# A change to a kernel

A Trainium2 kernel in raw Bass. Each change is traced through the code before it is run; then its result is given, and at the end why.

## The inputs

From the reference program:

~~~python
D_MODEL = 2048
BATCH = 1
SEQ = 256
DEPTH = 1
D_MIX = D_MODEL
D_LRU = D_MIX // 2
D_RWKV = D_MIX - D_LRU
LRU_HEADS = 8
LRU_HEAD_DIM = D_LRU // LRU_HEADS
CONV_WIDTH = 4
LRU_C = 8.0
RWKV_HEAD_DIM = 64
RWKV_HEADS = D_RWKV // RWKV_HEAD_DIM
DECAY_LORA = 64
AAA_LORA = 64
GATE_LORA = 160
RWKV_COLS = 3 * D_RWKV + DECAY_LORA + AAA_LORA + GATE_LORA
IN_COLS = 2 * D_LRU + RWKV_COLS
PEER_HEADS = 8
PEER_NKEYS = 128
PEER_EXPERTS = PEER_NKEYS * PEER_NKEYS
PEER_DQ = 256
PEER_DHALF = PEER_DQ // 2
PEER_TOPK = 16
PEER_BLOCK = 128
NORM_EPS = 1e-6
GN_EPS = 64e-5
kernel_name = "hybrid_rglru_rwkv7_peer"
~~~

The reference program's inputs, by name, type and shape:

~~~text
x: float32 [1, 256, 2048]
norm1_g: float32 [1, 2048]
w_in: float32 [1, 2048, 5408]
conv_w: float32 [1, 4, 1024]
conv_b: float32 [1, 1024]
lru_wa: float32 [1, 8, 128, 128]
lru_ba: float32 [1, 1024]
lru_wi: float32 [1, 8, 128, 128]
lru_bi: float32 [1, 1024]
lru_lambda: float32 [1, 1024]
rwkv_mu: float32 [1, 3360]
rwkv_w0: float32 [1, 1024]
rwkv_w2: float32 [1, 64, 1024]
rwkv_a0: float32 [1, 1024]
rwkv_a2: float32 [1, 64, 1024]
rwkv_g2: float32 [1, 160, 1024]
rwkv_k_k: float32 [1, 1024]
rwkv_k_a: float32 [1, 1024]
rwkv_r_k: float32 [1, 16, 64]
rwkv_lnx_w: float32 [1, 1024]
rwkv_lnx_b: float32 [1, 1024]
w_out: float32 [1, 2048, 2048]
norm2_g: float32 [1, 2048]
peer_wq: float32 [1, 2048, 2048]
peer_keys: float32 [1, 8, 2, 128, 128]
peer_u: float32 [1, 16384, 2048]
peer_v: float32 [1, 16384, 2048]
normf_g: float32 [2048]
~~~

## The kernel

This version passes the check below. Parts that the changes do not touch are left out, as marked.

~~~python
from contextlib import ExitStack
import numpy as np
import concourse.bass as bass
from concourse import mybir
F32 = mybir.dt.float32
F32R = mybir.dt.float32r
U32 = mybir.dt.uint32
BF16 = mybir.dt.bfloat16
ALU = mybir.AluOpType
ACT = mybir.ActivationFunctionType
AX_X = mybir.AxisListType.X
P = 128
# ... lines 13 to 16 left out
PIECE = 1024
# ... lines 18 to 21 left out
CHUNK = 64
# ... lines 23 to 66 left out
V_CUTS = (0, 512, 1024, DD, D)
# ... lines 68 to 73 left out
V_RAWS, V_HIS = 4, 3
# ... lines 75 to 87 left out
RWKV_JOBS += ["r0", "yc0", "st0", "sa0", "r1", "st1", "sa1", "r2", "yc1", "st2", "sa2", "r3", "sa3"]
RWKV_JOBS += ["yt"]
def psum_plan():
# ... lines 91 to 94 left out
    for g in range(GROUPS):
        for t in MARKS[g]:
            names.append(("tile", t, t % 2))
        for job in RWKV_JOBS:
# ... lines 99 to 101 left out
            if job in ("r0", "r2"):
# ... lines 103 to 118 left out
    for name, i, bank in names:
# ... lines 120 to 125 left out
    for (name, i), (bank, _) in PLAN.items():
# ... lines 127 to 129 left out
    return out
FULLS = full_counts()
def hybrid_layer_kernel(nc, a, out):
    ctx = ExitStack()
    with ctx:
        sems = {}
        def sem(name):
            if name not in sems:
                sems[name] = ctx.enter_context(nc.semaphore(name))
            return sems[name]
        base = [16512]
        def at(name, shape, dt, offset):
            return nc.alloc_sbuf_tensor_at(name, shape, dt, offset=offset)
        def place(name, shape, dt=F32):
            size = 4 * int(np.prod(shape[1:]))
            t = at(name, shape, dt, base[0])
            base[0] += (size + 31) // 32 * 32
            return t
        raw_at = base[0]
        raw = [place(f"raw{i}", [P, PIECE]) for i in range(NR)]
        lo = [at(f"lo{i}", [P, PIECE], F32R, raw_at + 4 * PIECE * i) for i in range(NR)]
        hi = [place(f"hi{i}", [P, PIECE], F32R) for i in range(NR)]
        hT_at = base[0]
        hT = place("hT", [P, 2, KC, SEQ], F32R)
        hT_hi, hT_lo = hT[:, 0], hT[:, 1]
        cols_at = base[0]
        cols = place("cols", [P, NCOL])
        ident = place("ident", [P, P])
        iota = place("iota", [P, P])
        scal = place("scal", [P, 64])
        idx_at = base[0]
        idxT = place("idxT", [P, 3, SEQ])
        xpad = at("xpad", [P, SEQ + 3], F32, idx_at + 1024)
        diag = [at(f"diag{i}", [P, P], F32, idx_at + o) for i, o in enumerate((448, 2080))]
        mshift_at = base[0]
        mshift = [place(f"mshift{i}", [P, 1 + SEQ]) for i in range(2)]
        ARENA = (base[0] + 31) // 32 * 32
        ARENA_F = 32768
        end = ARENA + 4 * ARENA_F
        identb = at("identb", [P, P], BF16, end)
        assert end + 256 <= nc.sbuf_usable_end, (end, nc.sbuf_usable_end)
        def ar(name, first, shape, dt=F32):
            assert first + int(np.prod(shape[1:])) * (2 if dt == BF16 else 4) // 4 <= ARENA_F, name
            return at(name, shape, dt, ARENA + 4 * first)
        Zq = ar("Zq", 0, [P, N_QUAD, SEQ, 4])
        f = [0]
        def nx(name, shape, dt=F32):
            t = ar(name, f[0], shape, dt)
            f[0] += int(np.prod(shape[1:]))
            return t
        blk_t = nx("blk", [P, P])
        blk = blk_t[:, :]
        masks = nx("masks", [P, N_MASK - 1, CHUNK])
        mU, m0, m0T = masks[:, 0:2], masks[:, 2], masks[:, 3]
        idc = nx("idc", [P, CHUNK])
        idcb = nx("idcb", [P, CHUNK], BF16)
        d0scan = nx("d0scan", [P, 8 * 65])
        wa2 = nx("wa2", [P, D_LRU])
        g2 = nx("g2", [P, 2, D_LRU])
        wai = nx("wai", [P, 2, CT, P])
        xc = nx("xc", [P, CT, SEQ])
        gate = nx("gate", [P, CT, SEQ])
        yR_hi = nx("yR_hi", [P, CT, SEQ], F32R)
        yR_lo = nx("yR_lo", [P, CT, SEQ], F32R)
        rkv = [nx(f"rkv{i}", [P, 3, 2, SEQ]) for i in range(2)]
        lora = nx("lora", [P, 3, SEQ])
        group_at = f[0]
        w65 = nx("w65", [P, 8, 65])
        aT = nx("aT", [P, 2, SEQ])
        inv_at = f[0]
        iP = nx("iP", [P, 2, SEQ])
        kk = nx("kk", [P, 2, SEQ])
        k2 = nx("k2", [P, 2, SEQ])
        bb = nx("bb", [P, 2, SEQ])
        sq = nx("sq", [P, 2, SEQ])
        gT = nx("gT", [P, 2, SEQ])
        P65 = nx("P65", [P, 8, 65])
        ARt = nx("ARt", [P, 2, 2, SEQ])
        ym_at = f[0]
        bt = nx("bt", [P, 2, SEQ])
        kt = nx("kt", [P, 2, SEQ])
        rk = nx("rk", [P, 2, SEQ])
        bon = nx("bon", [P, 2, SEQ])
        Vt = nx("Vt", [P, 2, NT2, P])
        Bt = nx("Bt", [P, 2, NT2, P])
# ... lines 215 to 221 stand in the diff
        TT = ar("TT", inv_at + 512, [P, 8, CHUNK])
# ... lines 223 to 229 stand in the diff
        x_sb = ar("x_sb", group_at, [P, NT2, D])
        x_sq = ar("x_sq", group_at + 4096, [P, NT2, D])
        yL_hi = ar("yL_hi", group_at, [P, CT, SEQ], F32R)
        yL_lo = ar("yL_lo", group_at + 2048, [P, CT, SEQ], F32R)
        lr = ar("lr", group_at + 4096, [P, CT, SEQ])
        li = ar("li", group_at + 6144, [P, CT, SEQ])
        la = ar("la", group_at + 8192, [P, CT, SEQ])
        lt = ar("lt", group_at + 10240, [P, CT, SEQ])
        x2 = ar("x2", 0, [P, NT2, D])
        x2_sq = ar("x2_sq", 4096, [P, 8, 512])
        keysT = ar("keysT", 20480, [P, 2 * HEADS, NKEY])
        TK = TOPK_TILE * SEQ
        qT = [ar(f"qT{i}", TK + i * SEQ, [P, SEQ]) for i in range(2)]
        tk_s = ar("tk_s", TK + 512, [P, P])
        tk_cand = ar("tk_cand", TK + 640, [P, TOPK, TOPK])
        tk_cand2 = ar("tk_cand2", TK + 896, [P, TOPK * TOPK])
        tk_sv = ar("tk_sv", TK + 1152, [P, 2, TOPK])
        tk_si = ar("tk_si", TK + 1184, [P, 2, TOPK], U32)
        tk_pos = ar("tk_pos", TK + 1216, [P, TOPK], U32)
        tk_ab = ar("tk_ab", TK + 1232, [P, 2, TOPK], U32)
        sif = ar("sif", TK + 1280, [P, NT2, 2, HEADS, TOPK])
        abf = ar("abf", TK + 1792, [P, NT2, 2, HEADS, TOPK])
        best = ar("best", TK + 2304, [P, NT2, HEADS, TOPK])
        sel = ar("sel", TK + 2560, [P, NT2, 3, HEADS * TOPK])
        sm = ar("sm", TK + 3328, [P, NT2, HEADS])
        sub = ar("sub", TK + 4096, [P, NT2, 2 * HEADS, P])
        oneh = ar("oneh", TK + 4096, [P, HEADS * TOPK, TOPK])
        jrow = ar("jrow", TK + 3584, [P, NT2, PICKS], BF16)
        rowf = ar("rowf", TK + 3712, [P, NT2, PICKS])
        row_ids = at("row_ids", [P, NT2, PICKS], U32, mshift_at)
        wgt = at("wgt", [P, SEQ], F32, mshift_at + 1024)
        vraw = [at(f"vraw{i}", [P, DD], F32, raw_at + 4 * DD * i) for i in range(V_RAWS)]
        vlo = [at(f"vlo{i}", [P, DD], F32R, raw_at + 4 * DD * i) for i in range(V_RAWS)]
        vhi = [at(f"vhi{i}", [P, DD], F32R, raw_at + 24576 + 4 * DD * i) for i in range(V_HIS)]
        oneJ = [at(f"oneJ{i}", [P, TOK4, P], F32, raw_at + 43008 + 2048 * i) for i in range(N_ONEJ)]
        oneG = [at(f"oneG{i}", [P, TOK4, P], F32, raw_at + 51200 + 2048 * i) for i in range(2)]
# ... lines 266 to 283 left out
        sums = ar("sums", 0, [P, NT2, DS])
# ... lines 285 to 287 left out
        ps = ctx.enter_context(nc.psum_tensor("ps", [P, 8, 512], F32))
# ... lines 289 to 329 left out
        def bank(name, i):
            return ps[:, PLAN[name, i][0]]
# ... lines 332 to 343 left out
        def wait_read(eng, name, i):
            b, n = PLAN[name, i]
            eng.wait_ge(free[b], n + 1)
# ... lines 347 to 356 left out
        def _(sync):
# ... lines 358 to 418 left out
            for q in range(4):
                part = slice((q % 2) * PIECE, (q % 2 + 1) * PIECE)
                sync.wait_ge(sem("y_done"), q + 1)
                sync.dma_start(outv[:, q // 2, part], xr[:, q // 2, part]).then_inc(sem("out_sent"), 16)
            sync.wait_ge(sem("out_sent"), 64)
        @block.gpsimd
        def _(pool):
            pool.dma_start(ident[:, :], a["consts"][:, 0:P]).then_inc(sem("ident_in"), 16)
# ... lines 427 to 432 left out
            pool.dma_start(blk, a["consts"][:, 2 * P:3 * P]).then_inc(sem("blk_in"), 16)
            for q in range(2):
                rows = slice(CHUNK * q, CHUNK * q + CHUNK)
                pool.dma_start(masks[rows, :, :], a["consts"][rows, 3 * P:m_end].rearrange(
                    "p (m q) -> p m q", q=P)[:, :, rows]).then_inc(sem(f"masks_in{q}"), 16)
# ... lines 438 to 473 left out
            def scaled(g):
# ... lines 475 to 478 left out
                nc.gpsimd.tensor_tensor(
                    oneG[g % 2][:, :, :], one_i(g)[:, :, :],
                    wgt[:, TOK4 * g:TOK4 * g + TOK4].unsqueeze(2).broadcast_to([P, TOK4, P]),
# ... lines 482 to 520 left out
        def _(act):
# ... lines 522 to 533 left out
            def squares(x, sq_out, cuts, wait_sum):
                for q, (t, j) in enumerate(SUM_ORDER):
                    wait_sum(q, t, j)
                    first, end = cuts[j], cuts[j + 1]
                    nc.scalar.activation(sq_out[:, q, 0:end - first], x[:, t, first:end], ACT.Square,
# ... lines 539 to 591 left out
            for g in range(GROUPS):
# ... lines 593 to 599 left out
                for c in range(2):
                    ins = nc.scalar.activation(
                        w65[:, 4 * c:4 * c + 4, 1:65],
                        bank("zw", g)[:, c * SEQ:(c + 1) * SEQ].rearrange("p (k t) -> p k t", t=CHUNK),
# ... lines 604 to 614 left out
                nc.scalar.activation(iP[:, :, :].rearrange("p c (k t) -> p (c k) t", t=CHUNK),
                                     P65[:, :, 1:65], ACT.Exp, scale=0.5 * EXPM).then_inc(
                    sem("ip_done"), 1)
                act.wait_ge(sem("ip_done"), g + 1)
                nc.scalar.activation(P65[:, :, :], P65[:, :, :], ACT.Exp, scale=-0.5 * EXPM).then_inc(
# ... lines 620 to 626 left out
                for name, dst in (("vt", Vt), ("bt", Bt), ("kt", Kt)):
# ... lines 628 to 631 left out
                for lv in range(1, 6):
                    for half in range(2):
                        for name, dst in (("t", Tm), ("tt", TT)):
# ... lines 635 to 638 left out
                            nc.scalar.activation(
                                dst[:, 4 * half:4 * half + 4].rearrange("p a b -> p (a b)"),
                                bank(job, g)[:, 0:4 * CHUNK], ACT.Copy).then_inc(freed(job, g), 1)
                for c in range(4):
                    rows = slice(64 * (c % 2), 64 * (c % 2) + 64)
                    wait_full(act, f"r{c}", g)
                    nc.scalar.activation(Rm[rows, :, :].rearrange("p a b -> p (a b)"),
                                         bank(f"r{c}", g)[rows, 0:256], ACT.Copy).then_inc(
# ... lines 647 to 778 left out
            def act_hi(q, part=slice(0, 4)):
                if q >= 2:
                    act.wait_ge(mm_done, 2 * T_V + 8 * (q - 1))
                nc.scalar.activation(
                    a_hi[q % 2][:, part, :].rearrange("p k (g t) -> p k g t", t=TOK4),
                    Zq[:, q].rearrange("p t k -> p (t k)").rearrange(
                        "p (g k t) -> p k g t", k=4, t=TOK4)[:, part], ACT.Copy).then_inc(
# ... lines 786 to 793 left out
            for k in range(2 * V_HIS, 2 * N_V):
                v_hi(k)
                done = k - 2 * V_HIS
                if done % 8 == 7 and done // 8 + 2 < N_QUAD:
                    act_hi(done // 8 + 2)
# ... lines 799 to 802 left out
        def _(dve):
            chain = [0]
            V = nc.vector
            def link(ins):
                chain[0] += 1
                ins.then_inc(sem("dve_chain"), 1)
                dve.wait_ge(sem("dve_chain"), chain[0])
# ... lines 810 to 819 left out
            def ts(o, i, s1, s2, op0, op1=None):
                return V.tensor_scalar(o, i, s1, s2, op0, op1) if op1 is not None else \
                    V.tensor_scalar(o, i, s1, None, op0)
            def stt(o, i0, s, i1, op0, op1):
                return V.scalar_tensor_tensor(out=o, in0=i0, scalar=s, in1=i1, op0=op0, op1=op1)
            def diagonals(i):
                dve.wait_ge(sem("sd_done"), i + 1)
                link(V.reciprocal(rs, sd))
                for t in range(NT2):
                    ts(diag[t][:, :], ident[:, :], rs[:, t:t + 1], None, ALU.mult).then_inc(
# ... lines 830 to 856 left out
            for dst, name in ((hw0, "w0"), (ha0, "a0"), (hba, "ba"), (hbi, "bi")):
                ts(dst, colr(name), 0.5, None, ALU.mult)
            ts(omu, colr("mu"), -1.0, 1.0, ALU.mult, ALU.add)
            link(ts(oka, colr("k_a"), -1.0, 1.0, ALU.mult, ALU.add))
            link(ts(sp[5], colr("lam"), -1.0, None, ALU.mult))
            mark(V.tensor_tensor(sp[0], colr("lam"), sp[5], ALU.max), "lam_abs", 1)
            dve.wait_ge(sem("lam_exp"), 1)
            mark(ts(sp[2], sp[1], 1.0, None, ALU.add), "lam_u", 1)
            link(ts(sp[4], sp[2], -1.0, None, ALU.add))
# ... lines 866 to 871 left out
            link(ts(psp, sp[4], 4.0, None, ALU.mult))
            link(ts(nsp, sp[4], -4.0, None, ALU.mult))
            V.tensor_copy(identb[:, :], ident[:, :])
            for q in range(2):
                rows = slice(CHUNK * q, CHUNK * q + CHUNK)
                V.tensor_copy(idc[rows, :], ident[rows, rows])
                ins = V.tensor_copy(idcb[rows, :], ident[rows, rows])
# ... lines 879 to 882 left out
            def result(t):
                kind, c = ORDER[t]
                if kind == "xb":
                    wait_read(dve, "tile", t)
                    link(ts(xc[:, c], xpad[:, 3:3 + SEQ], col("conv_w", 3 * CT + c), col("conv_b", c),
# ... lines 888 to 904 left out
            for t in range(9):
                tile(t)
                if t == 4:
                    dve.wait_ge(sem("lora_act"), 2)
                    mark(ts(lora[:, 1:3], lora[:, 1:3], 0.5, 0.5, ALU.mult, ALU.add), "lora_done", 1)
            def unit_rows(g, t):
# ... lines 911 to 913 left out
                link(V.tensor_tensor(yd, yd, gsd[:, t].unsqueeze(2).broadcast_to([P, 4, 64]),
# ... lines 915 to 919 left out
            for g in range(GROUPS):
# ... lines 921 to 929 left out
                for c in range(2):
                    link(ts(kk[:, c], K[:, c], cg("k_k", c), None, ALU.mult))
                mark(V.tensor_tensor(sq[:, :, :], kk[:, :, :], kk[:, :, :], ALU.mult), "sq_done", g + 1)
                wait_read(dve, "zw", g)
                link(ts(w65[:, :, 1:65], w65[:, :, 1:65], 1.0, None, ALU.add))
                mark(V.tensor_tensor_scan(P65[:, :, :].rearrange("p a b -> p (a b)"), d0scan[:, :],
# ... lines 936 to 939 left out
                link(ts(kn[:, :], kn[:, :], 1e-12, None, ALU.max))
                link(V.reciprocal(kn[:, :], kn[:, :]))
                mark(V.tensor_copy(sq[:, :, :].rearrange("p c (k i) -> p (c k) i", i=64),
                                   kn[:, :].unsqueeze(2).broadcast_to([P, 8, 64])), "kn_done", g + 1)
                wait_read(dve, "za", g)
                link(ts(aT[:, :, :], aT[:, :, :], 0.5, 0.5, ALU.mult, ALU.add))
                for c in range(2):
                    link(ts(k2[:, c], aT[:, c], cg("k_a", c), oka[:, 2 * g + c:2 * g + c + 1],
# ... lines 948 to 962 left out
                link(stt(ARt[:, 0].rearrange("p c (k t) -> p (c k) t", t=CHUNK),
                         kk[:, :, :].rearrange("p c (k t) -> p (c k) t", t=CHUNK), -1.0,
                         P65[:, :, 0:64], ALU.mult, ALU.mult))
                mark(V.tensor_tensor(ARt[:, 1].rearrange("p c (k t) -> p (c k) t", t=CHUNK),
                                     R.rearrange("p c (k t) -> p (c k) t", t=CHUNK),
                                     P65[:, :, 1:65], ALU.mult), "ar_done", g + 1)
# ... lines 969 to 971 left out
                                       Vv.rearrange("p c t -> p (c t)"), ALU.mult), "bsum", g)
                def mask_b(mask, n):
                    return mask.unsqueeze(1).broadcast_to([P, n, CHUNK])
                def masked(job, dst):
                    return V.tensor_tensor(
                        dst, bank(job, g).rearrange("p (n w q) -> p n w q", n=4, w=2),
                        mU.unsqueeze(1).broadcast_to([P, 4, 2, CHUNK]), ALU.mult)
                for par in range(2):
                    mine = slice(4 * par, 4 * par + 4)
                    wait_full(dve, f"m1_{par}", g)
                    V.tensor_tensor(TT[:, mine, :], bank(f"m1_{par}", g).rearrange(
                        "p (n w q) -> p n w q", n=4, w=2)[:, :, 0], mask_b(m0T, 4), ALU.mult)
                    out_of(masked(f"m1_{par}", L1[:, mine]), f"m1_{par}", g)
                    wait_full(dve, f"m3_{par}", g)
                    out_of(V.tensor_tensor(
                        Tm[:, mine, :], bank(f"m3_{par}", g)[:, 0:4 * CHUNK].rearrange(
                            "p (n q) -> p n q", n=4), mask_b(m0, 4), ALU.mult), f"m3_{par}", g)
                    V.tensor_tensor(Tm[:, mine, :], Tm[:, mine, :], mask_b(idc[:, :], 4), ALU.add)
                    mark(V.tensor_tensor(TT[:, mine, :], TT[:, mine, :], mask_b(idc[:, :], 4), ALU.add),
                         "first_inverse", 2 * g + par + 1)
                for par in range(2):
                    wait_full(dve, f"m2_{par}", g)
                    out_of(masked(f"m2_{par}", L2[:, 4 * par:4 * par + 4]), f"m2_{par}", g)
                mid = marks.pop(0)
                for lv in range(1, 6):
                    for half in range(2):
                        job = f"y{lv}_{half}"
                        wait_full(dve, job, g)
                        out_of(V.tensor_tensor(Ym[:, 4 * half:4 * half + 4],
                                               bank(job, g)[:, 0:4 * CHUNK].rearrange(
                                                   "p (a q) -> p a q", a=4),
                                               mask_b(masks[:, 3 + lv], 4), ALU.mult), job, g)
                    if lv < 3:
                        lo_piece(2 * mid + 1 + lv)
                    if lv == 3:
# ... lines 1007 to 1025 stand in the diff
                        wait_full(dve, f"yc{t}", g)
                        yp = bank(f"yc{t}", g)[:, 0:256].rearrange("p (h i) -> p h i", h=4)
                        yd = y_tm[:, t].rearrange("p c (h i) -> p (c h) i", h=2)
                        link(V.tensor_reduce(gsum[:, t], yp, AX_X, ALU.add))
                        out_of(stt(yd, gsum[:, t].unsqueeze(2).broadcast_to([P, 4, 64]), -1.0 / 64, yp,
                                   ALU.mult, ALU.add), f"yc{t}", g)
                        link(V.tensor_tensor(ysq[:, :, :], yd, yd, ALU.mult))
                        mark(V.tensor_reduce(gvar[:, t], ysq[:, :, :], AX_X, ALU.add),
                             "gvar_done", 2 * g + t + 1)
                    m(6 + c)
                    if c == 2:
                        unit_rows(g, 0)
                unit_rows(g, 1)
                dve.sem_inc(sem("y_rows_done"), 1)
                wait_full(dve, "yt", g)
                for c in range(2):
                    ins = ts(yT[:, c], bank("yt", g)[:, c * SEQ:(c + 1) * SEQ], cg("lnw", c),
                             cg("lnb", c), ALU.mult, ALU.add)
                out_of(ins, "yt", g)
                link(V.tensor_tensor(yT[:, :, :], yT[:, :, :], bon[:, :, :], ALU.add))
                mark(V.tensor_tensor(yT[:, :, :], yT[:, :, :], gT[:, :, :], ALU.mult), "y_f32", g + 1)
                dve.wait_ge(sem("yR_hi"), g + 1)
                mark(V.tensor_tensor(yR_lo[:, 2 * g:2 * g + 2, :], yT[:, :, :],
                                     yR_hi[:, 2 * g:2 * g + 2, :].bitcast(F32), ALU.subtract),
                     "yR_lo", g + 1)
            result(N_IN - 1)
            def lo_out(first, last):
                for n in range(first, last + 1):
                    lo_piece(2 * T_OUT + n)
            lo_out(2, 3)
            wait_read(dve, "lru", CT - 1)
            link(stt(li[:, :, :], li[:, :, :], 1.0, xc[:, :, :], ALU.add, ALU.mult))
            lo_out(4, 4)
            dve.wait_ge(sem("lt_done"), 1)
            dve.wait_ge(sem("la_done"), 1)
            link(V.tensor_tensor(lr[:, :, :], la[:, :, :], la[:, :, :], ALU.mult))
# ... lines 1062 to 1102 left out
            def head_steps(h, t):
# ... lines 1104 to 1106 left out
                def sums():
                    link(V.tensor_copy(sif[:, t, :, h, :], tk_si[:, :, :]))
                    link(V.tensor_tensor(
                        tk_cand[:, :, :], tk_sv[:, 0].unsqueeze(2).broadcast_to([P, TOPK, TOPK]),
                        tk_sv[:, 1].unsqueeze(1).broadcast_to([P, TOPK, TOPK]), ALU.add))
                def places():
                    link(ts(tk_ab[:, 0], tk_pos[:, :], 4, None, ALU.logical_shift_right))
                    link(ts(tk_ab[:, 1], tk_pos[:, :], 15, None, ALU.bitwise_and))
# ... lines 1115 to 1131 left out
            for t in range(NT2):
                steps.append(lambda t=t: link(V.tensor_copy(sm[:, t], best[:, t, :, 0])))
                steps.append(lambda t=t: link(V.tensor_tensor(
                    best[:, t], best[:, t], sm[:, t].unsqueeze(2).broadcast_to([P, HEADS, TOPK]),
                    ALU.subtract)))
            steps.append(lambda: dve.sem_inc(sem("best_sub"), 1))
            for t in range(NT2):
                for p in range(2):
                    def one_hot(t=t, p=p):
                        link(V.tensor_tensor(
                            oneh[:, :, :],
                            abf[:, t, p].rearrange("p h k -> p (h k)").unsqueeze(2).broadcast_to(
                                [P, HEADS * TOPK, TOPK]),
                            iota[:, 0:TOPK].unsqueeze(1).broadcast_to([P, HEADS * TOPK, TOPK]),
                            ALU.is_equal))
                    def keys(t=t, p=p):
                        o4 = oneh[:, :, :].rearrange("p (h k) a -> p h k a", h=HEADS)
                        link(V.tensor_tensor(
                            o4, o4, sif[:, t, p].unsqueeze(2).broadcast_to([P, HEADS, TOPK, TOPK]),
# ... lines 1151 to 1160 left out
            def softmax():
                dve.wait_ge(sem("best_exp"), 1)
                for t in range(NT2):
                    link(V.tensor_reduce(sm[:, t], best[:, t], AX_X, ALU.add))
                    link(V.reciprocal(sm[:, t], sm[:, t]))
                    link(V.tensor_tensor(
                        sel[:, t, 2].rearrange("p (h k) -> p h k", h=HEADS), best[:, t],
                        sm[:, t].unsqueeze(2).broadcast_to([P, HEADS, TOPK]), ALU.mult))
# ... lines 1169 to 1181 left out
            link(V.tensor_tensor_reduce(out=tk_s[:, :], in0=ident[:, :], in1=iota[:, :], scale=1.0,
                                        scalar=0.0, op0=ALU.mult, op1=ALU.add, accum_out=p_number))
            link(ts(minus_p, p_number, -1.0, None, ALU.mult))
            V.memset(one_c, 1.0).then_inc(sem("p_made"), 1)
            def one_hots(g):
                tok = slice(TOK4 * g, TOK4 * g + TOK4)
                for made, out_name, q, n in ((madeJ, "oneJ", 1, 3), (madeI, "oneI", 0, 2)):
                    if g >= n:
                        dve.wait_ge(sem(f"{out_name}_out{g % n}"), 16 * (g // n))
                    V.tensor_tensor(
                        made[g % n][:, :, :], idxT[:, q, tok].unsqueeze(2).broadcast_to([P, TOK4, P]),
                        iota[:, :].unsqueeze(1).broadcast_to([P, TOK4, P]), ALU.is_equal).then_inc(
# ... lines 1194 to 1213 left out
            def one_hot_jt(g):
# ... lines 1215 to 1219 left out
                ts(one_jt(g)[:, :, :], cast_tokens(g), p_number, None, ALU.is_equal).then_inc(
# ... lines 1221 to 1233 left out
            for s in range(N_TOK4 + S_LAG):
# ... lines 1235 to 1238 left out
                if s % 4 == 2 and 6 <= s <= N_TOK4 + 2:
                    b = (s - 6) // 4
                    dve.wait_ge(sem("gelu_done"), b + 1)
                    part = slice(16 * b, 16 * b + 16)
                    V.tensor_tensor(wgt[:, part], wgt[:, part], idxT[:, 2, part], ALU.mult).then_inc(
# ... lines 1244 to 1248 left out
            def act_lo(q, part=slice(0, 4), step=0):
                dve.wait_ge(sem("ahi_done"), step + 1 if q == 0 else 4 + q)
                V.tensor_tensor(
                    a_lo[q % 2][:, part, :].rearrange("p k (g t) -> p k g t", t=TOK4),
                    Zq[:, q].rearrange("p t k -> p (t k)").rearrange(
                        "p (g k t) -> p k g t", k=4, t=TOK4)[:, part],
                    a_hi[q % 2][:, part, :].bitcast(F32).rearrange("p k (g t) -> p k g t", t=TOK4),
# ... lines 1256 to 1267 left out
            for k in range(2 * V_HIS, 2 * N_V):
                v_lo(k)
                done = k - 2 * V_HIS
                if done % 8 == 7 and done // 8 + 2 < N_QUAD:
                    act_lo(done // 8 + 2)
                picked(done)
# ... lines 1274 to 1286 left out
            for q in range(4):
                part = slice((q % 2) * PIECE, (q % 2 + 1) * PIECE)
                stt(xr[:, q // 2, part], xr[:, q // 2, part], rs[:, q // 2:q // 2 + 1], gf[:, part],
                    ALU.mult, ALU.mult).then_inc(sem("y_done"), 1)
        @block.tensor
        def _(pe):
            def mm(o, lhsT, rhs, start, stop):
                return nc.tensor.matmul(o, lhsT, rhs, start=start, stop=stop, skip_group_check=True)
            def project(n, o, turning=None):
                half = n % 2
                for k in range(8):
# ... lines 1298 to 1301 left out
                    mm(o, wh, hT_hi[:, kc], half == 0 and k == 0, False)
                    mm(o, wh, hT_lo[:, kc], False, False)
                    ins = mm(o, wl, hT_hi[:, kc], False, half == 1 and k == 7)
                ins.then_inc(mm_done, 1)
            def tile_part(t, half, first, last):
# ... lines 1307 to 1312 left out
                for k in range(first, last):
                    kc = 8 * half + k
                    wh, wl = (w[n % NR][:, k * P:(k + 1) * P] for w in (hi, lo))
                    mm(o, wh, hT_hi[:, kc], kc == 0, False)
                    mm(o, wh, hT_lo[:, kc], False, False)
                    ins = mm(o, wl, hT_hi[:, kc], False, kc == 15)
# ... lines 1319 to 1326 left out
            def wide_tile(t):
                wait_free(pe, "tile", t)
                for half in range(2):
                    n = 2 * t + half
                    pe.wait_ge(lo_done, n + 1)
                    for k in range(8):
                        kc = 8 * half + k
                        wh, wl = (w[n % NR][:, k * P:(k + 1) * P] for w in (hi, lo))
                        mm(bank("tile", t).rearrange("p (a t) -> p a t", a=2), wh, hT[:, :, kc],
                           kc == 0, False)
                        ins = mm(bank("tile", t)[:, 0:SEQ], wl, hT_hi[:, kc], False, kc == KC - 1)
                    ins.then_inc(mm_done, 1)
            def rows_out(n, act_hi, act_lo, banks, start, stop):
                for t in range(NT2):
                    ah, al = (x[:, t * P:(t + 1) * P] for x in (act_hi, act_lo))
                    for w, lhsT, s, e in ((hi[n % NR], ah, start, False), (lo[n % NR], ah, False, False),
                                          (hi[n % NR], al, False, stop)):
                        for j in range(2):
                            ins = mm(banks(t, j), lhsT, w[:, j * 512:(j + 1) * 512], s, e)
                ins.then_inc(mm_done, 1)
            def turn(i, job, rows):
                pe.wait_ge(sem("diag_done"), 2 * i + 2)
                for j in range(8):
                    wait_free(pe, job, j)
                    for c in range(2):
                        for t in range(NT2):
                            kc = 2 * j + c
                            ins = mm(bank(job, j)[:, c * SEQ + t * P:c * SEQ + (t + 1) * P],
                                     rows[:, t, kc * P:(kc + 1) * P], diag[t][:, :],
# ... lines 1356 to 1364 left out
            for g in range(GROUPS):
# ... lines 1366 to 1374 left out
                def done(ins, name):
                    ins.then_inc(full[PLAN[name, g][0]], 1)
# ... lines 1377 to 1381 left out
                for c in range(2):
                    izw = mm(ozw[:, c * SEQ:(c + 1) * SEQ], wa2[0:64, chans(c)], lora[0:64, 0],
                             c == 0, c == 1)
                    iza = mm(oza[:, c * SEQ:(c + 1) * SEQ], wa2[64:128, chans(c)], lora[64:128, 0],
                             c == 0, c == 1)
                done(izw, "zw")
                done(iza, "za")
                o = job("gate")
                for c in range(2):
                    for k in range(2):
                        ins = mm(o[:, c * SEQ:(c + 1) * SEQ], g2[:, k, chans(c)], lora[:, 1 + k],
                                 c == 0 and k == 0, c == 1 and k == 1)
                done(ins, "gate")
# ... lines 1395 to 1397 left out
                for c in range(2):
                    for t in range(NT2):
                        q = 2 * c + t
                        ins = mm(o[:, 2 * q:2 * q + 2], sq[:, c, t * P:(t + 1) * P], blk[:, 0:P:64],
                                 q == 0, q == 3)
                done(ins, "ss")
# ... lines 1404 to 1406 left out
                for q in range(4):
                    ins = mm(o[:, q * P:(q + 1) * P],
                             sq[:, q // 2, (q % 2) * P:(q % 2 + 1) * P], ident[:, :], q == 0, q == 3)
                done(ins, "kb")
# ... lines 1411 to 1413 left out
                done(mm(o, blk, rk[:, :, :].rearrange("p c t -> p (c t)"), True, True), "bsum")
                for name, src in (("vt", vv), ("bt", bt), ("kt", kt)):
# ... lines 1416 to 1418 left out
                    for c in range(2):
                        for t in range(NT2):
                            q = 2 * c + t
                            ins = nc.tensor.transpose(o[:, q * P:(q + 1) * P],
                                                      src[:, c, t * P:(t + 1) * P], ident[:, :])
                    done(ins, name)
                pe.wait_ge(sem("ar_done"), g + 1)
                def half_rows(q):
                    return slice(CHUNK * q, CHUNK * q + CHUNK)
                def scores(kind, width, lhs, rhs):
                    outs = [job(f"{kind}_{par}") for par in range(2)]
                    for c in range(2):
                        for t in range(NT2):
                            for q in range(2):
                                tok = slice(t * P + CHUNK * q, t * P + CHUNK * q + CHUNK)
                                at_n = width * CHUNK * (2 * c + t)
                                first, last = c == 0 and t == 0, c == 1 and t == 1
                                ins = []
                                for par in range(2):
                                    o = outs[par][half_rows(q), at_n:at_n + width * CHUNK]
                                    if width == 2:
                                        o = o.rearrange("p (w q) -> p w q", w=2)
                                    ins.append(mm(o, lhs(half_rows(par), c, tok),
                                                  rhs(half_rows(par), c, tok), first, last))
                    for par in range(2):
                        done(ins[par], f"{kind}_{par}")
                scores("m1", 2, lambda hp, c, tok: bt[hp, c, tok], lambda hp, c, tok: ARt[hp, :, c, tok])
                scores("m3", 1, lambda hp, c, tok: ARt[hp, 0, c, tok], lambda hp, c, tok: bt[hp, c, tok])
                scores("m2", 2, lambda hp, c, tok: kt[hp, c, tok], lambda hp, c, tok: ARt[hp, :, c, tok])
                mid = marks.pop(0)
                tile_part(mid, 0, 0, 8)
                def blocks(o, half, lhs, rhs, first):
                    for n in range(4):
                        for q in range(2):
                            rows = half_rows(q)
                            ins = mm(o[rows, CHUNK * n:CHUNK * n + CHUNK], lhs(rows, 4 * half + n),
                                     rhs(rows, 4 * half + n), first and n == 0, n == 3)
                    return ins
                for lv in range(1, 6):
                    for half in range(2):
# ... lines 1459 to 1463 left out
                        for q in range(2):
                            rows = half_rows(q)
                            mm(o[rows, 0:4 * CHUNK].rearrange("p (a q) -> p a q", a=4),
                               identb[rows, rows],
                               idcb[rows, :].unsqueeze(1).broadcast_to([CHUNK, 4, CHUNK]), True, False)
                        done(blocks(o, half, lambda rows, n: L1[rows, n, 0], lambda rows, n: Tm[rows, n],
                                    False), f"y{lv}_{half}")
                    if lv < 5:
                        tile_part(mid, 1, 2 * lv - 2, 2 * lv - 1)
                    for half in range(2):
                        wait_read(pe, f"y{lv}_{half}", g)
                        if lv > 1:
                            wait_read(pe, f"tt{lv - 1}_{half}", g)
                        if lv < 5:
                            o = job(f"t{lv}_{half}")
                            done(blocks(o, half, lambda rows, n: TT[rows, n], lambda rows, n: Ym[rows, n],
                                        True), f"t{lv}_{half}")
                        o = job(f"tt{lv}_{half}")
                        done(blocks(o, half, lambda rows, n: Ym[rows, n], lambda rows, n: TT[rows, n],
                                    True), f"tt{lv}_{half}")
                    if lv < 5:
                        tile_part(mid, 1, 2 * lv - 1, 2 * lv)
                for name in ("vt", "bt", "kt", "m2_0", "m2_1", "tt5_0", "tt5_1"):
                    wait_read(pe, name, g)
                def head(hl):
                    return 4 * (hl % 2) + 2 * (hl // 2)
                def by_blocks(o, lhs, rhs, first, last):
                    for hl in range(4):
                        for q in range(2):
                            rows = half_rows(q)
                            ins = mm(o[rows, CHUNK * hl:CHUNK * hl + CHUNK], lhs(rows, head(hl)),
                                     rhs(rows, hl), first and hl == 0, last and hl == 3)
                    return ins
                for c in range(4):
                    rows, t = half_rows(c % 2), c // 2
                    tok = slice(64 * c, 64 * c + 64)
                    def values(part, hl):
# ... lines 1501 to 1526 stand in the diff
                    for hl in range(4):
                        ins = mm(osa[rows, 64 * hl:64 * hl + 64], TT[rows, head(hl) + t], Rm[rows, hl],
                                 hl == 0, hl == 3)
                    done(ins, f"sa{c}")
                    if c < 3:
                        m(6 + c, (0,))
# ... lines 1533 to 1541 stand in the diff
                                       lambda part, hl: SA[part, t, hl], False, True), f"yc{t}")
                    m(6 + c, (1,) if c < 3 else (0, 1))
                o = job("yt")
                pe.wait_ge(sem("y_rows_done"), g + 1)
                for c in range(2):
                    for t in range(NT2):
                        q = 2 * c + t
                        ins = nc.tensor.transpose(o[:, q * P:(q + 1) * P], y_tm[:, t, c], ident[:, :])
                done(ins, "yt")
            pe.wait_ge(sem("wa_in"), 16)
            pe.wait_ge(sem("wi_in"), 16)
            pe.wait_ge(sem("conv_done"), CT)
            def lru_gates(c):
                wait_free(pe, "lru", c)
                for q in range(2):
                    ins = mm(bank("lru", c)[:, q * SEQ:(q + 1) * SEQ], wai[:, q, c], xc[:, c],
                             q == 0, q == 1)
                ins.then_inc(full[PLAN["lru", c][0]], 1)
            def out_piece(c, half):
                n = 2 * (T_OUT + c) + half
                if c == 0:
                    for t in range(NT2):
                        for j in range(2):
                            wait_free(pe, "out", 4 * t + 2 * half + j)
                yh, yl = (yR_hi, yR_lo) if c < CT else (yL_hi, yL_lo)
                if c < CT:
                    pe.wait_ge(sem("yR_lo"), c // 2 + 1)
                else:
                    pe.wait_ge(sem("yL_lo"), 1)
                pe.wait_ge(lo_done, n + 1)
                rows_out(n, yh[:, c % CT], yl[:, c % CT],
                         lambda t, j: bank("out", 4 * t + 2 * half + j), c == 0, c == N_OUT - 1)
            for c in range(4):
                lru_gates(c)
            out_piece(0, 0)
            for c in range(4, CT):
# ... lines 1578 to 1583 left out
            def key_scores(t):
# ... lines 1585 to 1587 left out
                for tt in range(NT2):
                    ins = mm(bank("sub", t)[:, tt * P:(tt + 1) * P], qT[t % 2][:, tt * P:(tt + 1) * P],
# ... lines 1590 to 1596 left out
            for i in range(N_U):
                if i == U_FIRST:
                    pe.wait_ge(sem("sel_done"), 1)
                    for q in range(3):
                        wait_free(pe, "idx", q)
                        for t in range(NT2):
                            ins = nc.tensor.transpose(bank("idx", q)[:, t * P:(t + 1) * P], sel[:, t, q],
                                                      ident[:, :])
                        ins.then_inc(full[PLAN["idx", q][0]], 1)
                wide_tile(T_U + i)
            def picks(g):
# ... lines 1608 to 1610 left out
                for k in range(TOK4):
                    ins = mm(pick_bank(g)[:, k * P:(k + 1) * P], one_jt(g)[:, k],
                             Zq[:, :, TOK4 * g + k, :], k == 0, k == TOK4 - 1)
                ins.then_inc(sem("picks_out"), 1)
            def gates(g):
# ... lines 1616 to 1619 left out
                for k in range(TOK4):
                    ins = mm(gate_bank(g)[:, k * P:(k + 1) * P], oneJ[g % N_ONEJ][:, k], oneG[g % 2][:, k],
                             k == 0, k == TOK4 - 1)
                ins.then_inc(sem("gates_made"), 1)
            def weights_out(t):
                pe.wait_ge(sem("w_done"), 8 * t + 8)
                nc.tensor.transpose(sum_bank(t)[:, 0:P], wgt[:, t * P:(t + 1) * P],
                                    ident[:, :]).then_inc(sem("wT_out"), 1)
# ... lines 1628 to 1639 left out
            for i in range(N_V):
                pe.wait_ge(sem("alo_done"), i + 1 if i < 4 else 4 + i // 4)
                for half in range(2):
                    pe.wait_ge(lo_done, 2 * (T_V + i) + half + 1)
                    for t in range(NT2):
                        ah, al = (x[(i // 4) % 2][:, i % 4, t * P:(t + 1) * P] for x in (a_hi, a_lo))
                        for w, lhsT, s, e in ((vhi[i % V_HIS], ah, i == 0, False),
                                              (vlo[i % V_RAWS], ah, False, False),
                                              (vhi[i % V_HIS], al, False, i == N_V - 1)):
                            for j in range(2 * half, 2 + half):
                                first, end = V_CUTS[j], V_CUTS[j + 1]
                                ins = mm(ps[:, 3 * t + j, 0:end - first], lhsT, w[:, first:end], s, e)
                    ins.then_inc(mm_done, 1)
def _consts():
    t, s = np.arange(P)[:, None], np.arange(P)[None, :]
    eye = np.eye(P)
    same = (t // CHUNK) == (s // CHUNK)
    def pairs(lv):
        return ((t >> (lv + 1)) == (s >> (lv + 1))) & ((t >> lv) % 2 == 1) & ((s >> lv) % 2 == 0)
    blk = ((t // 64) == (s // 64)).astype(np.float32)
    masks = [blk, same & (t < s), same & (t <= s), pairs(0), pairs(0).T]
# ... lines 1661 to 1664 left out
    parts = [eye, np.broadcast_to(s, (P, P))] + masks + [reset.reshape(P, -1)]
# ... lines 1666 to 1675 left out
def kernel(**inputs):
# ... lines 1677 to 1683 left out
    for t, (kind, c) in enumerate(ORDER):
        first = starts[kind] + c * P
        part = w_in[:, first:first + P]
        padded[:, t * P:t * P + part.shape[1]] = part
# ... lines 1688 to 1713 left out
~~~

## The check

Each version is built for the chip and then run in the instruction-level simulator with its race detector on. The run must end, and the outputs must be finite and agree with the reference within bounds. A version can fail by a data race, a semaphore race, a deadlock, NaN or inf, wrong values, a read of memory that it has not written, or a refusal by the build. The simulator fills memory that was never written with NaN and refuses most reads of bytes that still belong to an earlier tile.

## Change 1, to the kernel above

~~~diff
--- before.py
+++ after.py
@@ -215,7 +215,7 @@
         Kt = nx("Kt", [P, 2, NT2, P])
         L1 = nx("L1", [P, 8, 2, CHUNK])
         L2 = nx("L2", [P, 8, 2, CHUNK])
-        ST1 = nx("ST1", [P, 2, P])
+        ST1 = nx("ST1", [P, 2, 64])
         kn = nx("kn", [P, 8])
         gsum, gvar, gsd = (nx(name, [P, NT2, 4]) for name in ("gsum", "gvar", "gsd"))
         Tm = ar("Tm", inv_at, [P, 8, CHUNK])
@@ -223,7 +223,7 @@
         Ym = ar("Ym", ym_at, [P, 8, CHUNK])
         Rm = ar("Rm", group_at, [P, 4, 64])
         SA = ar("SA", group_at + 256, [P, NT2, 4, 64])
-        ST = [ar("ST0", group_at + 768, [P, 2, P]), ST1]
+        ST = [ar("ST0", group_at + 768, [P, 2, 64]), ST1]
         y_tm = ar("y_tm", inv_at, [P, NT2, 2, P])
         yT = ar("yT", inv_at + 512, [P, 2, SEQ])
         ysq = ar("ysq", ym_at, [P, 4, 64])
@@ -1007,19 +1007,16 @@
                         result(mid - 1)
                 for c in range(4):
                     rows = slice(64 * (c % 2), 64 * (c % 2) + 64)
-                    if c < 3:
-                        pcm = sq[:, c % 2].rearrange("p (c q) -> p c q", c=2)
-                        for ct in range(2):
-                            k = 4 * ct + c
-                            link(ts(pcm[:, ct], blk, P65[:, k, 64:65], None, ALU.mult))
                     wait_full(dve, f"sa{c}", g)
                     out_of(V.tensor_copy(SA[rows, c // 2].rearrange("p a b -> p (a b)"),
                                          bank(f"sa{c}", g)[rows, 0:256]), f"sa{c}", g)
                     if c < 3:
                         wait_full(dve, f"st{c}", g)
+                        decay = P65[:, :, 64:65].rearrange("p (a k) o -> p a (k o)", a=2)[:, :, c:c + 1]
                         out_of(V.tensor_tensor(ST[(c + 1) % 2][:, :, :],
-                                               bank(f"st{c}", g)[:, 0:256].rearrange(
-                                                   "p (c q) -> p c q", c=2), pcm, ALU.mult),
+                                               bank(f"st{c}", g)[:, 0:P].rearrange(
+                                                   "p (c q) -> p c q", c=2),
+                                               decay.broadcast_to([P, 2, 64]), ALU.mult),
                                f"st{c}", g)
                     if c % 2:
                         t = c // 2
@@ -1501,26 +1498,30 @@
                         return Vt[part, hl // 2, t, 64 * (hl % 2):64 * (hl % 2) + 64]
                     o = job(f"r{c}")
                     if c % 2 == 0:
-                        ins = by_blocks(o, lambda part, n: L2[part, n + t, 0], values, True, False)
-                    if c:
-                        wait_read(pe, f"st{c - 1}", g)
-                        for ct in range(2):
-                            ins = mm(o[rows, ct * P:(ct + 1) * P], ARt[:, 0, ct, tok],
-                                     ST[c % 2][:, ct], False, c % 2 == 1)
-                    done(ins, f"r{c}")
-                    if c % 2 == 0:
+                        ins = by_blocks(o, lambda part, n: L2[part, n + t, 0], values, True, c == 0)
+                        if c == 0:
+                            done(ins, "r0")
                         oy = job(f"yc{t}")
                         by_blocks(oy, lambda part, n: L2[part, n + t, 1], values, True, False)
                     if c:
-                        for ct in range(2):
-                            mm(oy[rows, ct * P:(ct + 1) * P], ARt[:, 1, ct, tok], ST[c % 2][:, ct],
-                               False, False)
+                        wait_read(pe, f"st{c - 1}", g)
+                        for hl in range(4):
+                            ct, par = hl // 2, half_rows(hl % 2)
+                            ins = mm(o[rows, CHUNK * hl:CHUNK * hl + CHUNK], ARt[par, 0, ct, tok],
+                                     ST[c % 2][par, ct], False, hl == 3)
+                            other, hy = half_rows(1 - hl % 2), hl ^ 1
+                            mm(oy[rows, CHUNK * hy:CHUNK * hy + CHUNK], ARt[other, 1, ct, tok],
+                               ST[c % 2][other, ct], False, False)
+                        done(ins, f"r{c}")
                     if c < 3:
                         o = job(f"st{c}")
                         for ct in range(2):
-                            mm(o[:, ct * P:(ct + 1) * P], Kt[rows, ct, t], Vt[rows, ct, t], ct == 0, False)
+                            for par in range(2):
+                                mm(o[half_rows(par), CHUNK * ct:CHUNK * ct + CHUNK],
+                                   Kt[rows, ct, t, CHUNK * par:CHUNK * par + CHUNK],
+                                   Vt[rows, ct, t, CHUNK * par:CHUNK * par + CHUNK], ct == 0, False)
                         if c:
-                            mm(o[:, 0:256], ident[:, :], ST[c % 2][:, :, :].rearrange("p c q -> p (c q)"),
+                            mm(o[:, 0:P], ident[:, :], ST[c % 2][:, :, :].rearrange("p c q -> p (c q)"),
                                False, False)
                     osa = job(f"sa{c}")
                     wait_read(pe, f"r{c}", g)
@@ -1533,9 +1534,10 @@
                     wait_read(pe, f"sa{c}", g)
                     if c < 3:
                         for ct in range(2):
-                            ins = mm(o[:, ct * P:(ct + 1) * P], Bt[rows, ct, t],
-                                     SA[rows, t, 2 * ct:2 * ct + 2].rearrange("p a b -> p (a b)"),
-                                     False, ct == 1)
+                            for par in range(2):
+                                ins = mm(o[half_rows(par), CHUNK * ct:CHUNK * ct + CHUNK],
+                                         Bt[rows, ct, t, CHUNK * par:CHUNK * par + CHUNK],
+                                         SA[rows, t, 2 * ct + par], False, ct == 1)
                         done(ins, f"st{c}")
                     if c % 2:
                         done(by_blocks(oy, lambda part, n: L1[part, n + t, 1],
~~~

### Trace

1. The hunks in order.
   - Allocation: `ST1` goes from `[P, 2, P]` to `[P, 2, 64]`, so `kn`, `gsum`, `gvar`, `gsd` move down.
   - `ST0` at `group_at + 768` gets the same new shape.
   - DVE: the `pcm` products in `sq` go. The `st{c}` read takes columns 0:128 and multiplies by a broadcast `decay` view of `P65`.
   - PE, `r`/`yc`: `r0` is signalled early with stop set, `job("yc{t}")` comes before the wait on `st{c-1}`, and the state matmuls become eight K=64 ones, alternating between `o` and `oy`.
   - PE, `st`: Kt·Vt is computed per parity into `[64, 64]` blocks, and the identity matmul covers 0:128.
   - PE, `st` end: Bt·SA is computed per parity.

2. Space and overlays. Offsets in words from `group_at`: `w65` 0–519, `aT` 520–1031, six arrays of 512 up to 4104, `P65` up to 4624, `ARt` up to 5648, `bt`..`bon` up to 7696, `Vt`/`Bt`/`Kt` up to 9232, `L1`/`L2` up to 11280. `ST1` now ends at 11408 instead of 11536, and the small arrays follow within the old extent. `ST0` covers 768–895, inside its old 768–1023, above `SA` (256–767). Nothing grows, and no printed overlay gains a neighbour.

3. Does the compact layout carry the same state? The old `ST` was the product with `pcm = blk * P65[:, 4*ct+c, 64]`, zero off the two diagonal 64-blocks. The new partition 64·par+i, block ct, holds only the diagonal block. Writers: for ct=0, par=1, `o[64:128, 0:64]` takes `Kt[rows, 0, t, 64:128]` against `Vt[rows, 0, t, 64:128]`, which is the old columns 64:128 on partitions 64:128. For Bt, `SA[rows, t, 2*ct + par]` is head hl = 2ct+par, the numbering that `sa` wrote in columns 64·hl. The identity matmul adds `[P, 128]` of `ST` in the same (ct, column) order. The content agrees.

4. Written-bits of `st`. Order for c=0: (ct0, par0) start, (ct0, par1) start, (ct1, par0), (ct1, par1). The Trainium skill's PSUM page says a starting matmul clears the bank only on the quadrants written. So par0 clears partitions 0:64 and par1 clears 64:128. The par1 clear does not touch par0's bits, and ct1 finds clear bits and overwrites. The identity and Bt then add. Every element of columns 0:128 is written before the DVE reads that range. The last Bt pair has ct=1, and `done(ins, f"st{c}")` sits on the last matmul of the four. Closed.

5. Decay view. `P65[:, :, 64:65]` is `[P, 8, 1]`; splitting 8 as (2, 4) and merging (k o) gives `[P, 2, 4]` with step 65 in k. The slice `c:c+1` leaves `[P, 2, 1]`, index 4·ct+c, broadcast to `[P, 2, 64]`. For c=2, ct=1 that is k=6, as in the removed `k = 4 * ct + c`. The merge of a step-65 dimension with a size-1 dimension is representable as an access pattern; whether the rearrange accepts it rests on unseen library code. The operands are one PSUM input, one SBUF input and an SBUF fp32 output, which VectorE allows.

6. Does removing the `link`ed `ts` drop a needed order? Those links covered the `pcm` write before its own use. `P65` was last written by ACT's second Exp, before the DVE's `ARt` products of the same group, which already read it. `sq` is now last touched by PE in `kb`; the next group's `sq` write follows the DVE's use of that group's later results. SA and ST writes stand behind `wait_full`. No other access loses its wait.

7. State read of `r`. c=1: `rows` 64:128, tok 64:128. hl=0 uses `ARt[0:64, 0, 0, tok]` and `ST[1][0:64, 0]` into columns 0:64; hl=1 partitions 64:128 into 64:128; hl=2 ct=1 into 128:192; hl=3 into 192:256. For `oy`, hl=0 gives hy=1 with partitions 64:128 and ct=0; hl=3 gives hy=2 with partitions 0:64 and ct=1. Every head is covered once, with matching parity. c=2 uses rows 0:64 and `ST[0]`; c=3 rows 64:128 and `ST[1]`. Operands start at 0 or 64 on both sides, and `scores` also crosses row half and column half, so that placement is exercised.

8. Can two row tiles hit one bank and quadrant together? The Trainium skill's PSUM page warns that two TensorE writes from different row tiles into one bank × quadrant collide. Issue order at c=1: (o, row 0), (oy, row 64), (o, row 64), (oy, row 0), (o, row 0), (oy, row 64), (o, row 64), (oy, row 0). Neighbours with different row tiles go to different banks. The second `o` write uses row tile 64, queued behind the equally long `oy` write on that same tile, which started after the first `o` write. The matmuls also start and complete in program order. The first `o` write is therefore finished, or at its edge. The alternation is what closes it. In `st` both parities share the row tile and differ in quadrant.

9. Stop at `r0`, then adding in `r1`. `by_blocks(..., True, c == 0)` sets stop at hl=3 for both halves, and r1 later adds onto rows 64:128 with start False. The skill gives the stop flag no effect on bits, and `mm` passes `skip_group_check=True`. The bits on all 256 columns were set by `by_blocks`, so r1 adds onto chunk 1's part. r0 itself is read only on rows 0:64.

10. Signals. c=0 signals r0 once inside the branch; c=1, 2, 3 signal once after the loop, on the hl=3 `o` matmul. The trailing `oy` matmul goes to another open bank, so ACT's copy of `r{c}` does not meet it.

11. Does `job("yc1")` before `wait_read(st1)` make a cycle? The job order stays r2, yc1, st2, sa2, as in `RWKV_JOBS`. The earlier users of any bank were all signalled before c=2, among them yc0 and st1 at c=1. DVE frees `yc0` in its c=1 pass and ACT frees r1; neither needs r2. The bank assignment is not printed, but any earlier job has this property. No cycle.

12. WAR on `ST`. DVE writes `ST[1]` at c=2 after full `st2`; PE's last reads of `ST[1]` before that are at c=1, earlier in its order. At c=1 `ST[0]` is written, then read at c=2 behind `wait_read(st1)`. The next group's c=0 write of `ST[1]` follows its `st0`, issued after the c=3 reads. Ordered.

13. No printed line yields a certain fault. The riskiest new access is the row-tile alternation into `o` and `oy`, closed by `hy = hl ^ 1` with `other`; after it comes the `(k o)` view. The forecast is that the run ends with matching values.

Verdict before the run: it passes the check (chance of passing: 83 in 100).

### Result

The version failed with a data race.

~~~text
PsumBankConflict: PSUM bank conflict (core 0): PE WRITE(ps) and the earlier PE WRITE(ps) both use PSUM bank 3, partitions 64-95, and nothing orders them: the earlier instruction is PE instruction #1102 and engine PE is only synchronized with PE instructions through #1077. PSUM collision: two Tensor Engine matmuls from different row tiles (stationary operands at SBUF partitions 0 and 64, tiling mode 64x64) write the same PSUM bank quadrant (partitions 64-127 and 64-127) without ordering. The PE array runs different row tiles of one tiling mode concurrently; on trn2 this is NRT error 1004 (PSUM_COLLISION) at 4 or more fp32 columns per matmul and silently wrong sums at 1-2 columns.
Prior Instruction I-12846 :  PE Matmult wait:S[bank_free5]>=9 out=[dt.float32@ps_set+263680:[[4096, 64], [1, 64]]] in=[dt.float32@ST1_111_set:[[128, 64], [1, 64]], dt.float32@ARt_101_set+64:[[1024, 64], [1, 64]]] start_tensor_calc=False stop_tensor_calc=False tile_size=(64, 64) tile_position=(0, 64) 
Current Instruction I-12848 :  PE Matmult out=[dt.float32@ps_set+263744:[[4096, 64], [1, 64]]] in=[dt.float32@ST1_111_set+8192:[[128, 64], [1, 64]], dt.float32@ARt_101_set+65600:[[1024, 64], [1, 64]]] start_tensor_calc=False stop_tensor_calc=False tile_size=(64, 64) tile_position=(64, 64) 
~~~

## Trying a fix

The message pairs PE's I-12846 and I-12848, both writing bank 3, partitions 64-127. `ARt_101_set+64` and `ST1_111_set` are the c=1, hl=0 matmul from row tile 0; `ARt_101_set+65600` and `ST1_111_set+8192` are hl=1 from row tile 64, at columns 64:128 of `o`. The new K=64 loop over `hl` put them there. PE is ordered only through #1077, so step 8's alternation into `oy` orders nothing: queue order does not serialize row tiles. `oy` has the same slip, and at c=2 the preceding `by_blocks` writes partitions 0:64 from row tile 0 after the awaited `st1`. A repair must order, or avoid, each change of row tile of one tiling mode within one bank and quadrant. Grouping by `par`, with one completion wait between halves, covers both banks and keeps the compact state.

~~~diff
--- before.py
+++ after.py
@@ -1506,11 +1506,16 @@
                     if c:
                         wait_read(pe, f"st{c - 1}", g)
-                        for hl in range(4):
-                            ct, par = hl // 2, half_rows(hl % 2)
-                            ins = mm(o[rows, CHUNK * hl:CHUNK * hl + CHUNK], ARt[par, 0, ct, tok],
-                                     ST[c % 2][par, ct], False, hl == 3)
-                            other, hy = half_rows(1 - hl % 2), hl ^ 1
-                            mm(oy[rows, CHUNK * hy:CHUNK * hy + CHUNK], ARt[other, 1, ct, tok],
-                               ST[c % 2][other, ct], False, False)
+                        for par in range(2):
+                            part = half_rows(par)
+                            if par:
+                                pe.wait_ge(sem("state_half"), 3 * g + c)
+                            for ct in range(2):
+                                hl = 2 * ct + par
+                                mm(oy[rows, CHUNK * hl:CHUNK * hl + CHUNK], ARt[part, 1, ct, tok],
+                                   ST[c % 2][part, ct], False, False)
+                                ins = mm(o[rows, CHUNK * hl:CHUNK * hl + CHUNK], ARt[part, 0, ct, tok],
+                                         ST[c % 2][part, ct], False, hl == 3)
+                            if par == 0:
+                                ins.then_inc(sem("state_half"), 1)
                         done(ins, f"r{c}")
                     if c < 3:
~~~

The increment sits on the last row-tile-0 matmul, so the wait orders every earlier PE write before row tile 64 starts. Three increments per group give the counts 3*g+1 to 3*g+3, each posted before its wait, so no deadlock follows. The final `by_blocks` into `oy` stands behind `wait_read` of `sa{c}`, and in `st` each c uses one row tile for its K=64 matmuls. One more semaphore and faults later than this early stop remain the risks; a pass is likely. Chance of passing: 87 in 100.

The patched version passed the check.

The run confirms that ordering the row halves suffices for the check; the patched version was not run on a chip. The patch cures the fault: `pe.wait_ge(sem("state_half"), 3 * g + c)` orders row tile 64 after row tile 0 in both `o` and `oy`. It gives up overlap between the halves and keeps the compact `ST`. No run tested the `oy` pairing or the c=2 `by_blocks` pairing alone.

## Why change 1 failed

The rule that decides is the PSUM page's: different row tiles may not write one bank and quadrant at once, and software must order them. Disjoint columns do not help. Before the change, `ARt[:, 0, ct, tok]` was used against the whole `ST[c % 2][:, ct]`: each state matmul took all 128 rows, with zeros from `pcm` off the diagonal blocks, so no two row tiles were paired there.

For such overlapping writes the pages record error 1004 or wrong sums; whether the interposed `oy` matmul would always space these two apart on a chip was not run.

The trace in hindsight. Step 8 went wrong after finding the right hazard. It quoted the collision rule, listed the exact sequence, then decided: "The alternation is what closes it." The TensorE page gives start and end in program order, but also starts about 4 ns apart on different row tiles, so that order does not keep two writes apart. "or at its edge" already admitted no ordering. The step also lists only the order at c=1, and so leaves out the c=2 `by_blocks` writes from row tile 0 into the quadrants that row tile 64 then writes.

Step 7 leaned on `scores` because it too crosses row and column halves. The printed `outs = [job(f"{kind}_{par}") for par in range(2)]` shows what protected it: each row half has its own bank. In `by_blocks`, one `rows` picks both the row half and the output half, so the quadrants differ. The new loop has neither: its row half alternates inside one `o[rows, ...]`.

Step 13 repeats the mistake: it calls the alternation closed by `hy = hl ^ 1` and finds no certain fault in the printed lines.

To carry over. When matmuls run on row tiles of the array, as after this split into K=64 halves, list for each PSUM bank and quadrant the row tile of every write. Two different row tiles of one tiling mode need separate banks or quadrants or a real ordering; alternating banks between them is not one for this check.
